# A change to a kernel

A Trainium2 kernel in raw Bass. Each change is traced through the code before it is run; then its result is given, and at the end why.

## The inputs

From the reference program:

~~~python
D_MODEL = 1024
BATCH = 1
SEQ = 256
DEPTH = 2
CHUNK = 64
D_HEAD = 64
QBLOCK = 128
ROPE_THETA = 10000.0
EPS = 1e-6
A_HEADS = 4
A_DV = 2 * D_HEAD
B_HEADS = 8
B_LOOKBACK = 8
B_BAND = (B_LOOKBACK + 1) * CHUNK
B_MAX_REL = 256
B_REL_SIZE = CHUNK + B_MAX_REL
C_HEADS = 4
C_DV = 2 * D_HEAD
N_BRANCH = 3
D_FF = 2816
A_QK = A_HEADS * 2 * D_HEAD
A_V = A_HEADS * A_DV
B_QKV = B_HEADS * D_HEAD
C_QK = C_HEADS * D_HEAD
C_V = C_HEADS * C_DV
SPLITS = (A_QK, A_QK, A_V, B_QKV, B_QKV, B_QKV, C_QK, C_QK, C_V, C_V, N_BRANCH * D_MODEL)
IN_COLS = sum(SPLITS)
DEPTH_2 = 1
GRID_W = 64
CTX_LEN = 256
D_MIX = D_MODEL
F_WIDTH = D_MIX // 4
N_FGROUPS = 4
FGROUP_DIM = F_WIDTH // N_FGROUPS
SSD_WIDTH = D_MIX - F_WIDTH
SSD_HEAD_DIM = 64
SSD_HEADS = SSD_WIDTH // SSD_HEAD_DIM
SSD_GROUPS = 4
HEADS_PER_GROUP = SSD_HEADS // SSD_GROUPS
D_STATE = 128
BC_WIDTH = SSD_GROUPS * D_STATE
CONV_DIM = SSD_WIDTH + 2 * BC_WIDTH
D_CONV = 7
CHUNK_2 = 128
XBC_OFF = F_WIDTH + SSD_WIDTH
def setup_inputs(seed=0):
    out = dict(first_inputs(seed))
    for name, value in second_inputs(seed + 1).items():
        if name != "x":
            out[name + "_2"] = value
    return out
def setup_inputs(seed=0):
    import zlib
    import numpy as np
    out = dict(_drawn_inputs(seed))
    spreads = {}
    factors = {'ffn1_norm': 3.332,
     'a_q_norm': 4.504,
     'a_k_norm': 4.52,
     'a_lambda_q1': 4.159,
     'a_subln': 4.328,
     'b_q_norm': 8.0,
     'b_k_norm': 8.0,
     'c_out_norm': 16.975,
     'ffn2_norm': 4.953,
     'b_ada_2': 13.679,
     'g_post_mix_2': 23.712,
     'g_post_ffn_2': 23.832,
     'conv_b_2': 46.529,
     'd_skip_2': 46.222,
     'g_ssd_2': 23.336,
     'a_lambda_q2': 3.685,
     'b_rel_bias': 3.731,
     'ctx_2': 8.0,
     'c_ctx_2': 7.156,
     'g_pre_mix_2': 7.481,
     'g_pre_ffn_2': 6.224,
     'a_log_2': 3.793}
    for name, (base, spread) in spreads.items():
        noise = np.random.default_rng([zlib.crc32(name.encode()), seed]).standard_normal(out[name].shape)
        drawn = base * np.exp(spread * noise) if base else spread * noise
        out[name] = __import__('jax').numpy.asarray(drawn.astype(out[name].dtype))
    for name, factor in factors.items():
        out[name] = (out[name] * factor).astype(out[name].dtype)
    return out
~~~

## The kernel

This version passes the check below. Parts that the changes do not touch are left out, as marked.

~~~python
import math
from contextlib import ExitStack
import numpy as np
import concourse.bass as bass
from concourse import mybir
F32 = mybir.dt.float32
F32R = mybir.dt.float32r
ALU = mybir.AluOpType
ACT = mybir.ActivationFunctionType
AX = mybir.AxisListType
P = 128
D = 1024
KT = D // P
S = 256
ST = S // P
DEPTH = 2
# ... lines 17 to 22 left out
SLAB = BLK * P
FFN_SLABS = 3 * FI
NGRP = 9
PROJ0 = FFN_SLABS
GATE0 = PROJ0 + 2 * NGRP
NGATE = 12
BR0 = GATE0 + NGATE
WOUT0 = BR0 + 6
FFN20 = WOUT0 + 4
LAYER_SLABS = FFN20 + FFN_SLABS
WIN20 = 0
WIN2_SLABS = 12
WOUT20 = WIN20 + WIN2_SLABS
FFN30 = WOUT20 + 4
BLOCK2_SLABS = FFN30 + FFN_SLABS
N_SLABS = DEPTH * LAYER_SLABS + BLOCK2_SLABS
NS = 5
# ... lines 40 to 47 stand in the diff
    for g in range(N_SLABS):
        order.append((False, g))
        l, pos = divmod(g, LAYER_SLABS)
# ... lines 51 to 57 stand in the diff
    return order
STREAM = weight_stream()
PLACE = {g: i for i, (is_ada, g) in enumerate(STREAM) if not is_ada}
ADA_PLACE = {a: i for i, (is_ada, a) in enumerate(STREAM) if is_ada}
SPLITS = {g: sum(1 for h in range(g + 1) if PLACE[h] % NS == PLACE[g] % NS) for g in PLACE}
def at_least(eng, sem, n):
    if n > 0:
        eng.wait_ge(sem, n)
# ... lines 66 to 69 left out
        self.eng, self.sem, self.n = eng, sem, 0
    def done(self, ins):
        self.n += 1
        ins.then_inc(self.sem, 1)
        self.eng.wait_ge(self.sem, self.n)
# ... lines 75 to 99 left out
RB = 258
def build_program(nc, t):
    ctx = ExitStack()
    base = [1280]
    def at(name, shape, dtype, offset):
        return nc.alloc_sbuf_tensor_at(name, shape, dtype, offset=offset)
    def sb(name, shape, dtype=F32):
        size = 4 * int(np.prod(shape[1:]))
        base[0] += (size + 31) // 32 * 32
        return at(name, shape, dtype, base[0] - (size + 31) // 32 * 32)
# ... lines 110 to 113 left out
    assert ring0 % 256 == 0
    raw = sb("raw", [P, NS, SLAB])
    wlo = at("wlo", [P, NS, SLAB], F32R, ring0)
    whi = sb("whi", [P, NS, SLAB], F32R)
    xT = sb("xT", [P, KT, S])
    gains_all = sb("gains_all", [P, 3 * DEPTH * KT])
    hhi0 = operand_base()
    hhi = sb("hhi", [P, KT, S], F32R)
    hlo = sb("hlo", [P, KT, S], F32R)
    ident = sb("ident", [P, P])
# ... lines 124 to 129 stand in the diff
    t_gate = at("t_gate", [P, 512], F32, f0)
    t_up = at("t_up", [P, 512], F32, f0 + 2048)
# ... lines 132 to 139 left out
    rscale = sb("rscale", [P, RB])
    g0 = operand_base()
    gate_sig = sb("gate_sig", [P, 3 * KT, S])
    relbias = at("relbias", [P, BH, S], F32, g0 + 4 * 2 * KT * S)
    a0 = base[0]
    qkA = sb("qkA", [P, ST, 2, 512])
# ... lines 146 to 148 left out
    b0 = base[0]
    qkB = sb("qkB", [P, ST, 2, 512])
    y_b = at("y_b", [P, ST, 512], F32, b0)
    c0 = base[0]
    qkC = sb("qkC", [P, ST, 2, 256])
    t0 = base[0]
    tmp = sb("tmp", [P, 2, 1024])
    score0 = at("score0", [P, 8, P], F32, t0 + 4096)
    sq = at("sq", [P, KT, S], F32, t0)
    for first in (hhi0, g0, a0, c0, t0, base[0]):
        assert first % 256 == 192, first
    hid_hi, hid_lo = ([at(f"hid_{part}{b}", [P, 2, S], F32R, at_b + 2048 * j) for b, at_b in enumerate((c0, base[0]))]
                      for j, part in enumerate(("hi", "lo")))
    qkT = sb("qkT", [P, 8, S])
    sqB = at("sqB", [P, 2, 1024], F32, base[0])
    pT = sb("pT", [P, 16, P])
# ... lines 165 to 168 left out
    assert v0 % 256 == 192
    h1hi = sb("h1hi", [P, KT, S], F32R)
    h1lo = sb("h1lo", [P, KT, S], F32R)
    vA, vB, vC, gC = (at(name, [P, ST, 512], F32, hhi0 + 4096 * j) for j, name in enumerate(("vA", "vB", "vC", "gC")))
    m_hi = at("m_hi", [P, KT, S], F32R, hhi0)
    m_lo = at("m_lo", [P, KT, S], F32R, hhi0 + 8192)
    pv = sb("pv", [P, PVN])
    rope_cos = sb("rope_cos", [P, ST, HD])
    rope_sin = sb("rope_sin", [P, ST, HD])
    cosg = sb("cosg", [P, ST, 2, HD])
    sing = sb("sing", [P, ST, 2, HD])
    decay = sb("decay", [P, CH, S])
    small = sb("small", [P, 256])
    assert base[0] <= 229344, base[0]
    spare = [g0]
    def over(name, shape, dtype=F32):
        size = 4 * int(np.prod(shape[1:]))
        spare[0] += size
        return at(name, shape, dtype, spare[0] - size)
# ... lines 188 to 192 left out
    spare[0] = (spare[0] + 31) // 32 * 32
    seg = over("seg", [P, 2, 2, 3, P])
    assert spare[0] <= a0
    yw = at("yw", [P, XC, S], F32, spare[0] - 6144)
# ... lines 197 to 202 left out
    spare[0] = a0
# ... lines 204 to 212 left out
    d0 = spare[0]
# ... lines 214 to 219 left out
    hs0 = spare[0]
# ... lines 221 to 224 left out
    assert spare[0] <= 229344, spare[0]
# ... lines 226 to 231 stand in the diff
        return small2[:, sm_at[0] - n:sm_at[0]]
# ... lines 233 to 239 left out
    ps = ctx.enter_context(nc.psum_tensor("ps", [P, 8, 512], F32))
    ps_flat = ps[:, :, :].rearrange("p b n -> p (b n)")
    def sem(name):
        return ctx.enter_context(nc.semaphore(name))
# ... lines 244 to 247 left out
    const_landed = sem("const_landed")
# ... lines 249 to 260 left out
        sem(n) for n in ("gate_scaled", "gate_evac", "sig_ready", "hid_ready", "hid_hi_ready", "hid_lo_ready"))
# ... lines 262 to 265 left out
    att_free = sem("att_free")
# ... lines 267 to 277 left out
    act_step = sem("act_step")
# ... lines 279 to 285 stand in the diff
    dtT_ready, dt_tok_done = sem("dtT_ready"), sem("dt_tok_done")
# ... lines 287 to 291 left out
    sums_done, tail_exp_ready = sem("sums_done"), sem("tail_exp_ready")
# ... lines 293 to 299 left out
    NATT = 17
    TA, SA1, SA0, TB, WA, PVA, SB1, SB0, TC, WB1, PVB1, WB0, PVB0, SC, PVC, TYAB, TYC = range(NATT)
    def slab_used(eng, g):
# ... lines 303 to 308 stand in the diff
        else:
            slab_used(eng, BLOCK2_0 + WIN20 + c // 2)
# ... lines 311 to 314 left out
    def _(sp):
# ... lines 316 to 319 left out
        def load(g):
            while loaded[0] <= PLACE[g]:
# ... lines 322 to 325 left out
                sp.dma_start(raw[:, slot, :], t["w"][i]).then_inc(landed[slot], 16)
                loaded[0] += 1
        for l in range(DEPTH):
            first = l * LAYER_SLABS
            for pos in range(LAYER_SLABS):
                if pos == PROJ0 - 6:
                    at_least(sp, y_ready, 3 * l)
                    sp.dma_start(pv[:, :], t["pv"][l]).then_inc(pv_landed, 16)
                if pos == PROJ0 + 2:
                    at_least(sp, br_evac, 6 * l)
                    sp.dma_start(relbias[:, :, :], t["relbias"][l]).then_inc(bias_landed, 16)
                if l == DEPTH - 1 and pos == FFN20 + 8:
                    sp.wait_ge(m_ready, 2 * DEPTH)
                    for dst, src in ((ctxT, "ctx"), (dft_tok, "dft_tok"), (dft_chan, "dft_chan"), (tri, "tri"), (pc, "pc")):
                        sp.dma_start(dst.ap(), t[src]).then_inc(tables_landed, 16)
                load(first + pos)
        for pos in range(BLOCK2_SLABS):
            load(BLOCK2_0 + pos)
# ... lines 344 to 348 left out
    def _(pool):
        step = Steps(pool, pool_step)
        def cut_lo(g):
            slot = PLACE[g] % NS
            pool.wait_ge(hi_done[slot], SPLITS[g])
            pool.tensor_tensor(wlo[:, slot, :], raw[:, slot, :], whi[:, slot, :].bitcast(F32),
                               ALU.subtract).then_inc(lo_done[slot], 1)
        for n in range(NF3):
            for j in range(1, 4):
                pool.wait_ge(sq_ready, 4 * n + j + 1)
                ins = pool.tensor_tensor(sq[:, 0:2, :], sq[:, 0:2, :], sq[:, 2 * j:2 * j + 2, :], ALU.add)
# ... lines 360 to 366 left out
        for pos in range(WIN20 + 2, WOUT20):
            cut_lo(BLOCK2_0 + pos)
            for c in (2 * (pos - WIN20 - 3), 2 * (pos - WIN20 - 3) + 1):
# ... lines 370 to 376 left out
        for pos in range(WOUT20, FFN30 + 2):
            cut_lo(BLOCK2_0 + pos)
    @block.scalar
    def _(act):
        step = Steps(act, act_step)
        def cut_hi(g):
            if g >= N_SLABS:
                return
            slot = PLACE[g] % NS
            act.wait_ge(landed[slot], 16 * (PLACE[g] // NS + 1))
            act.activation(whi[:, slot, :], raw[:, slot, :], ACT.Copy).then_inc(hi_done[slot], 1)
# ... lines 388 to 397 left out
        def sigmoid(v):
# ... lines 399 to 404 stand in the diff
            act.activation(rsq0[:, 0:width], rsq0[:, 0:width], ACT.Exp, scale=-0.5).then_inc(rsq_ready, 1)
        def ffn(g0, f):
# ... lines 407 to 409 left out
            def hidden_hi(i):
# ... lines 411 to 413 left out
                act.activation(hid_hi[i % 2][:, :, :], t_hid[:, :], ACT.Copy).then_inc(hid_hi_ready, 1)
# ... lines 415 to 426 left out
        act.dma_start(cvec[:, :], t["cvec"]).then_inc(cvec_landed, 16)
        act.dma_start(ones[:, :], t["ones"]).then_inc(ones_landed, 16)
        for dst, src in ((ident, "ident"), (rope_cos, "rope_cos"),
                         (rope_sin, "rope_sin"), (decay, "decay")):
            act.dma_start(dst.ap(), t[src]).then_inc(const_landed, 16)
# ... lines 432 to 436 left out
        for l in range(DEPTH):
# ... lines 438 to 445 left out
            if l == 0:
                act.wait_ge(c_low, 1)
                sigmoid(csilu[:, :]).then_inc(c_sig, 1)
# ... lines 449 to 461 left out
            def group(g):
# ... lines 463 to 475 left out
            def evacuate(stage, dst, banks):
                act.wait_ge(att_full, l * NATT + stage + 1)
                act.activation(dst, ps_flat[:, 2048:2048 + banks], ACT.Copy).then_inc(att_free, 1)
# ... lines 479 to 497 left out
            group(2)
            cut_hi(m + 8)
            cut_hi(m + 9)
            group(3)
# ... lines 502 to 504 left out
            group(4)
# ... lines 506 to 509 left out
            group(5)
# ... lines 511 to 513 left out
            group(6)
# ... lines 515 to 517 left out
            group(7)
# ... lines 519 to 521 left out
            group(8)
# ... lines 523 to 555 left out
            act.wait_ge(att_full, l * NATT + TYAB + 1)
            act.activation(yT_hi[:, 0:8, :], ps_flat[:, 2048:4096], ACT.Copy).then_inc(yT_hi_ready, 1)
# ... lines 558 to 561 left out
            gate_exp(11)
            cut_hi(m + 34)
# ... lines 564 to 569 stand in the diff
                act.wait_ge(m_ready, 2 * l + half + 1)
                act.activation(m_hi[:, 4 * half:4 * half + 4, :], merged[:, 4 * half:4 * half + 4, :],
                               ACT.Copy).then_inc(m_hi_ready, 1)
# ... lines 573 to 575 left out
            split_piece(n + 2, 0)
            split_piece(n + 2, 1)
# ... lines 578 to 583 stand in the diff
            ffn(m, 2 * l + 1)
        act.wait_ge(tables_landed, 16 * 5)
# ... lines 586 to 590 left out
        b2 = BLOCK2_0
# ... lines 592 to 594 left out
        cut_hi(b2 + WIN20 + 2)
        rsqrt2(0, 512)
        for k in range(KT):
            act.wait_ge(h32_ready, k + 2)
            act.activation(hx_hi[:, k, :], h32[:, k, :], ACT.Copy).then_inc(hx_hi_ready, 1)
# ... lines 600 to 603 left out
        for p in range(WIN2_SLABS):
            for c in (2 * p, 2 * p + 1):
                if 1 <= c <= NCONV:
                    conv_exps(c - 1)
# ... lines 608 to 614 stand in the diff
            if p == 3:
                act.wait_ge(dt_u, 1)
                act.activation(dln, dabs, ACT.Ln).then_inc(dt_ln, 1)
        act.wait_ge(sums_done, 1)
        act.activation(tail_exp, ps[:, 6, 128:224], ACT.Exp).then_inc(tail_exp_ready, 1)
        act.wait_ge(dft1_done, 1)
        act.activation(w1[:, :, :], ps_flat[:, 0:1024], ACT.Copy).then_inc(w1_ready, 1)
        act.wait_ge(z_low, 1)
        sigmoid(zex[:, :, :]).then_inc(z_sig, 1)
        for j in range(10):
            act.wait_ge(tok_done, j + 1)
            dst = xs_tok[:, :, j * P:(j + 1) * P] if j < XC else b_tok[:, :, (j - XC) * P:(j - XC + 1) * P]
            act.activation(dst, ps[:, 4 + j % 2, :].rearrange("p (t n) -> p t n", n=P), ACT.Copy).then_inc(tok_ready, 1)
        act.wait_ge(dft2_done, 1)
        act.activation(ycat[:, 0:2, :], ps[:, 2, :], ACT.Copy).then_inc(dft_ready, 1)
        act.wait_ge(states_done, 2)
        for k in range(8):
            act.wait_ge(bc_done, k + 1)
            if k >= 2:
                act.wait_ge(y_step, k - 1)
# ... lines 635 to 642 stand in the diff
        act.wait_ge(dft_ready, 1)
        act.activation(hhi[:, 0:2, :], ycat[:, 0:2, :], ACT.Copy).then_inc(ycat_hi_ready, 1)
        rsqrt2(1, S)
        for j in range(1, 4):
            act.wait_ge(y_normed, j)
            act.activation(hhi[:, 2 * j:2 * j + 2, :], ycat[:, 2 * j:2 * j + 2, :], ACT.Copy).then_inc(ycat_hi_ready, 1)
        cut_hi(b2 + WOUT20 + 4)
        cut_hi(b2 + WOUT20 + 5)
        for j in range(4):
            slab_used(act, b2 + WOUT20 + j)
            act.activation(sq[:, 2 * j:2 * j + 2, :], ps[:, 4 + j, :], ACT.Square).then_inc(sq2_ready, 1)
        rsqrt2(2, S)
        cut_hi(b2 + FFN30 + 2)
# ... lines 656 to 659 left out
        for j in range(4):
            act.wait_ge(gx_ready, j + 1)
            act.activation(hhi[:, 2 * j:2 * j + 2, :], gx[:, j % 2, :], ACT.Copy).then_inc(h_hi_ready, 1)
        cut_hi(b2 + FFN30 + 3)
        ffn(b2 + FFN30, 2 * DEPTH)
        for j in range(4):
            if j < 3:
                act.wait_ge(acc_done, 3 * 2 * DEPTH + j + 1)
            else:
                slab_used(act, b2 + FFN30 + FFN_SLABS - 1)
# ... lines 670 to 672 left out
    def _(pe):
        def weights(g):
# ... lines 675 to 689 stand in the diff
            pe.matmul(out, w_lo, hi, start=False, stop=False, skip_group_check=skip)
            return pe.matmul(out, w_hi, lo, start=False, stop=stop, skip_group_check=skip)
        def token_sums(n, token_major):
            bank = 6 if token_major else 7
# ... lines 694 to 696 left out
            for k in range(2):
                ins = pe.matmul(ps[:, bank, 0:S], ones[:, :], sq[:, k, :], start=(k == 0), stop=(k == 1))
            if token_major:
                for tt in range(ST):
                    for k in range(2):
                        ins = pe.matmul(ps[:, bank, S + tt:S + tt + 1], sq[:, k, tt * P:(tt + 1) * P],
                                        ones[:, 0:1], start=(k == 0), stop=(k == 1))
            ins.then_inc(ssum_done, 1)
        def ffn(g0, f, n, h_hi, h_lo):
            def chunk(g, bank):
                slot = weights(g)
                for c in range(2):
                    for k in range(KT):
                        ins = block3(ps[:, bank, c * S:(c + 1) * S], slot, c * KT + k, h_hi[:, k, :],
# ... lines 711 to 722 left out
            at_least(pe, gate_evac, f * FI)
            at_least(pe, hid_ready, f * FI)
            for j in range(4):
                pe.wait_ge(h_lo_ready, 4 * n + j + 1)
                for half in range(2):
                    slot = weights(g0 + half) if j == 0 else PLACE[g0 + half] % NS
                    for c in range(2):
                        for k in (2 * j, 2 * j + 1):
                            ins = block3(ps[:, 4 + half, c * S:(c + 1) * S], slot, c * KT + k, h_hi[:, k, :], h_lo[:, k, :],
# ... lines 732 to 737 stand in the diff
                if i >= 2:
                    pe.wait_ge(gate_evac, f * FI + i - 1)
                elif f in (1, 3):
                    pe.wait_ge(mods_evac, f // 2 + 1)
# ... lines 742 to 758 left out
        for l in range(DEPTH):
# ... lines 760 to 762 left out
            def group(g):
                if g >= 2:
                    pe.wait_ge(proj_evac, NGRP * l + g - 1)
                for half in range(2):
                    slot = weights(m + PROJ0 + 2 * g + half)
                    for kk in range(4):
                        k = 4 * half + kk
                        if g == 0 and kk % 2 == 0:
                            pe.wait_ge(h_lo_ready, 4 * (n + 1) + k // 2 + 1)
                        w_hi, w_lo = (w[:, slot, kk * 512:(kk + 1) * 512] for w in (whi, wlo))
# ... lines 773 to 781 left out
            def stage(k):
                at_least(pe, att_free, l * NATT + k)
            def transposes(k, tiles):
                for j, tile in enumerate(tiles):
                    ins = pe.transpose(ps_flat[:, 2048 + j * P:2048 + (j + 1) * P], tile, ident[:, :])
# ... lines 787 to 796 left out
            def gate_slab(k):
                bank = (k + 2) % 4
# ... lines 799 to 802 left out
                slot = weights(m + GATE0 + k)
                for c in range(2):
                    for kk in range(KT):
# ... lines 806 to 821 left out
            if l == 0:
                pe.wait_ge(const_landed, 64)
# ... lines 824 to 836 left out
            group(8)
# ... lines 838 to 896 left out
            stage(TYAB)
            pe.wait_ge(y_ready, 3 * l + 2)
            transposes(TYAB, [y[:, tt, c * P:(c + 1) * P] for y in (y_a, y_b) for c in range(4) for tt in range(ST)])
            gate_slab(10)
# ... lines 901 to 912 stand in the diff
                    stage(NATT)
                if q >= 2:
                    pe.wait_ge(br_evac, 6 * l + q - 1)
                slot = weights(m + BR0 + q)
                for mm in range(4):
                    c = (q % 2) * 1024 + mm * S
                    for k in range(4):
                        kk = 4 * (q // 2) + k
                        ins = block3(ps_flat[:, c:c + S], slot, mm * 4 + k, yT_hi[:, kk, :], yT_lo[:, kk, :],
                                     start=(k == 0), stop=(k == 3))
                ins.then_inc(used[slot], 1)
            def wout(q, half):
                slot = weights(m + WOUT0 + q) if half == 0 else PLACE[m + WOUT0 + q] % NS
                pe.wait_ge(m_lo_ready, 2 * l + half + 1)
                for c in range(2):
                    for k in range(4 * half, 4 * half + 4):
                        ins = block3(ps[:, q, c * S:(c + 1) * S], slot, c * KT + k, m_hi[:, k, :],
# ... lines 930 to 944 stand in the diff
        def sums2(k, count, bank, src, waits):
            for j in range(count):
                if j % (count // len(waits)) == 0:
                    pe.wait_ge(sq2_ready, waits[j // (count // len(waits))])
                ins = pe.matmul(ps[:, bank, 0:src.shape[2]], ones[:, :], src[:, j, :],
                                start=(j == 0), stop=(j == count - 1))
            ins.then_inc(sum2_done, 1)
        pe.wait_ge(tables_landed, 16 * 5)
        pe.wait_ge(hid_ready, 2 * DEPTH * FI)
        sums2(0, KT, 3, sq2[:, :, :], [1])
        def projection(c):
            width = 512 if c <= 10 else S
            slot = weights(BLOCK2_0 + WIN20 + c // 2)
# ... lines 958 to 975 left out
        LE, GE, GT, LT = (tri[:, j, :] for j in range(4))
# ... lines 977 to 983 stand in the diff
                    ins = pe.transpose(ps[:, 5, 24 * j:24 * j + 24], dtT[0:24, j * P:(j + 1) * P], ident[0:24, 0:24])
                ins.then_inc(dt_tok_done, 1)
            if c == 10:
# ... lines 987 to 992 left out
                for q, terms in enumerate(sums):
                    for j, (lhs, rhs) in enumerate(terms):
# ... lines 995 to 1000 stand in the diff
                ins = pe.matmul(ps[:, tt, ch * S:(ch + 1) * S], ycat[:, ch, tt * P:(tt + 1) * P], dft_chan[:, :, :],
                                start=True, stop=True)
        ins.then_inc(dft1_done, 1)
        for j in range(10):
# ... lines 1005 to 1008 left out
            for q in range(4):
                ins = pe.transpose(ps[:, 4 + j % 2, q * P:(q + 1) * P], src[:, q * P:(q + 1) * P], ident[:, :])
# ... lines 1011 to 1020 left out
        pe.wait_ge(tail_exp_ready, 1)
        pe.wait_ge(mods_evac, DEPTH + 1)
# ... lines 1023 to 1027 left out
        def state(d, g, tiles):
            bank, col = tiles[0] + 2 * d + g // 2, (g % 2) * S
            pairs = tiles[1]
            for j, (lhs, rhs) in enumerate(pairs):
                ins = pe.matmul(ps[:, bank, col:col + 192], lhs[:, g * P:(g + 1) * P], rhs[:, g * 192:(g + 1) * 192],
# ... lines 1033 to 1046 left out
        ins.then_inc(states_done, 1)
        def decay_sums(k):
# ... lines 1049 to 1054 stand in the diff
                ins = pe.matmul(ps[:, 6 + d, 0:3 * P], ones[:, :], rows, start=True, stop=True)
            ins.then_inc(bc_done, 1)
        pe.wait_ge(h1_ready, 1)
        decay_sums(0)
# ... lines 1059 to 1064 stand in the diff
            for j in range(3):
# ... lines 1066 to 1068 left out
                for d in range(2):
                    carried = hstate[:, d, (tt if d == 0 else 1 - tt), cols]
# ... lines 1071 to 1076 stand in the diff
            for c in range(2):
# ... lines 1078 to 1086 left out
        ffn(BLOCK2_0 + FFN30, 2 * DEPTH, NF3, hhi, hlo)
        sums2(4, KT, 6, sq[:, :, :], [13, 14, 15, 16])
    @block.vector
    def _(dve):
        step = Steps(dve, dve_step)
        done = step.done
        def tt_(out, a, b, op):
            return dve.tensor_tensor(out, a, b, op)
        def newton(v, r0, s, out):
            done(tt_(s, r0, r0, ALU.mult))
            done(tt_(s, s, v, ALU.mult))
            done(dve.tensor_scalar(s, s, -0.5, 1.5, ALU.mult, ALU.add))
            return tt_(out, r0, s, ALU.mult)
        def cut_lo(g):
# ... lines 1101 to 1104 left out
            tt_(wlo[:, slot, :], raw[:, slot, :], whi[:, slot, :].bitcast(F32), ALU.subtract).then_inc(lo_done[slot], 1)
        def token_scale(n, width):
            bank = 6 if width == RB else 7
            dve.wait_ge(ssum_done, n + 1)
            dve.tensor_scalar(var[:, 0:width], ps[:, bank, 0:width], 1.0 / D, EPS, ALU.mult, ALU.add)\
               .then_inc(var_ready, 1)
# ... lines 1111 to 1120 stand in the diff
                ins = dve.scalar_tensor_tensor(h1lo[:, k, :], xT[:, k, :], gains_all[:, n * KT + k:n * KT + k + 1],
                                               h1hi[:, k, :].bitcast(F32), ALU.mult, ALU.subtract)
# ... lines 1123 to 1132 left out
        def add_ffn(g0, f):
            def update(j):
# ... lines 1135 to 1139 left out
                dve.scalar_tensor_tensor(x2, ps[:, j, :], 0.5, x2, ALU.mult, ALU.add).then_inc(x_ready, 1)
            return update
        def ffn(g0, f):
            r2b = rscale[:, 0:S].unsqueeze(1).to_broadcast([P, 2, S])
            pair = "p (a b) -> p a b"
            def gate(i):
                bank = 4 + 2 * (i % 2)
                slab_used(dve, g0 + 3 * i - 1 if i else g0)
                tt_(t_gate[:, :].rearrange(pair, a=2), ps[:, bank, :].rearrange(pair, a=2), r2b, ALU.mult)\
# ... lines 1149 to 1152 left out
            def up(i):
                bank = 5 + 2 * (i % 2)
# ... lines 1155 to 1157 left out
                tt_(t_hid[:, :], ps[:, bank, :], t_up[:, :], ALU.mult).then_inc(hid_ready, 1)
# ... lines 1159 to 1179 left out
        dve.tensor_scalar(csilu[:, :], cvec[:, :], LOWEST, None, ALU.max).then_inc(c_low, 1)
# ... lines 1181 to 1184 left out
        for l in range(DEPTH):
# ... lines 1186 to 1190 left out
            cut_lo(m + 3)
# ... lines 1192 to 1198 stand in the diff
            cut_lo(m + 2)
# ... lines 1200 to 1204 left out
            dve.wait_ge(const_landed, 64)
# ... lines 1206 to 1210 left out
            dve.tensor_reduce(lam_v, prod, AX.X, ALU.add).then_inc(lam_ready, 1)
# ... lines 1212 to 1222 left out
            done(tt_(lam, lam, lam_init, ALU.add))
            def small_rsqrt(k, width, scale):
                dve.wait_ge(step.sem, step.n)
                dve.tensor_scalar(small[:, 0:width], small[:, 0:width], scale, EPS, ALU.mult, ALU.add)\
# ... lines 1227 to 1230 left out
            def head_norm(k, qk, squares):
# ... lines 1232 to 1234 left out
                done(dve.tensor_reduce(small[:, 0:32], squares[:, :, :].rearrange("p a (h d) -> p (a h) d", d=HD), AX.X, ALU.add))
                small_rsqrt(k, 32, 1.0 / HD)
                done(tt_(heads, heads, small[:, 96:128].unsqueeze(2).to_broadcast([P, 32, HD]), ALU.mult))
            def rope(qk, tt, heads, cos, sin):
# ... lines 1239 to 1249 left out
                return tt_(x4, a4, b4, ALU.add)
# ... lines 1251 to 1270 left out
            def score_max(k, stage, score, keys, bias):
                dve.wait_ge(att_full, l * NATT + stage + 1)
# ... lines 1273 to 1277 left out
                ins.then_inc(att_free, 1)
                dve.wait_ge(att_free, l * NATT + stage + 1)
# ... lines 1280 to 1331 left out
            dve.wait_ge(att_free, l * NATT + PVA + 1)
# ... lines 1333 to 1341 left out
            def b_out(stage, tt, r):
                dve.wait_ge(att_full, l * NATT + stage + 1)
                split_h = "p (j c d) -> p j c d"
                inv = small[:, r:r + 8].rearrange("p (c j) -> p j c", c=2).unsqueeze(3).to_broadcast([P, 4, 2, HD])
                tt_(y_b[:, tt, :].rearrange(split_h, j=4, c=2), ps[:, 4, :].rearrange(split_h, j=4, c=2),
                    inv, ALU.mult).then_inc(att_free, 1)
# ... lines 1348 to 1363 left out
            dve.wait_ge(att_full, l * NATT + SC + 1)
# ... lines 1365 to 1370 left out
            ins.then_inc(att_free, 1)
# ... lines 1372 to 1374 left out
            dve.wait_ge(att_free, l * NATT + PVC + 1)
# ... lines 1376 to 1381 left out
            def transposed_lo(j, a, b):
                dve.wait_ge(yT_hi_ready, 2 * l + j + 1)
                tt_(yT_lo[:, a:b, :].rearrange("p a b -> p (a b)"), ps_flat[:, 2048:2048 + (b - a) * S],
                    yT_hi[:, a:b, :].rearrange("p a b -> p (a b)").bitcast(F32), ALU.subtract)\
                    .then_inc(att_free, 1)
# ... lines 1387 to 1393 left out
            for q in range(6):
                branch, half = q // 2, q % 2
                slab_used(dve, m + BR0 - PROJ0 + q)
# ... lines 1397 to 1401 left out
                else:
                    tt_(g, part, g, ALU.mult).then_inc(br_evac, 1)
                    dve.wait_ge(br_evac, 6 * l + q + 1)
                    ins = tt_(mg, mg, g, ALU.add)
# ... lines 1406 to 1420 left out
            wout0 = l * LAYER_SLABS + WOUT0
            def add_mixer(j):
                slab_used(dve, wout0 + j)
                x2 = xT[:, 2 * j:2 * j + 2, :].rearrange("p a b -> p (a b)")
                tt_(x2, x2, ps[:, j, :], ALU.add).then_inc(x_ready, 1)
# ... lines 1426 to 1434 left out
            add_mixer(3)
# ... lines 1436 to 1443 stand in the diff
            update(j)
# ... lines 1445 to 1447 left out
        def norm2_start(k, bank, width, channels):
            dve.wait_ge(sum2_done, k + 1)
            dve.tensor_scalar(var2[:, 0:width], ps[:, bank, 0:width], 1.0 / channels, EPS, ALU.mult, ALU.add)\
# ... lines 1451 to 1454 left out
        def norm2(k, bank, width, channels):
            norm2_start(k, bank, width, channels)
            norm2_end(k, width)
        def normalise(first, last):
            for k in range(first, last):
                for v, src in enumerate((xT, ctxT)):
                    ins = tt_(h32[:, k, v * S:(v + 1) * S], src[:, k, :], r2[:, v * S:(v + 1) * S], ALU.mult)
            done(ins)
# ... lines 1463 to 1471 stand in the diff
        done(dve.tensor_scalar(amix, mods[:, KT:2 * KT, :], 1.0, None, ALU.add))
        done(tt_(amix, amix, vec2("g_pre_mix").unsqueeze(2).to_broadcast([P, KT, 2]), ALU.mult))
        for k in range(KT):
            for v in range(2):
                h = h32[:, k, v * S:(v + 1) * S]
                ins = dve.tensor_scalar(h, h, amix[:, k, v:v + 1], mods[:, k, v:v + 1], ALU.mult, ALU.add)
# ... lines 1478 to 1482 left out
        def conv(j):
# ... lines 1484 to 1489 left out
            done(dve.tensor_scalar(dst[:, 0:width], src[:, 0:width], conv_w[:, j, half:half + 1], conv_b[:, j:j + 1],
                                   ALU.mult, ALU.add))
            x_src, x_dst = (v[:, 0:S].rearrange("p (r n) -> p r n", n=ROW) for v in (src, dst))
            for d in (-3, -2, -1, 1, 2, 3):
# ... lines 1494 to 1496 left out
                ins = dve.scalar_tensor_tensor(to, x_src[:, :, lo + d:ROW + hi + d], w, to, ALU.mult, ALU.add)
                if width == 512:
                    to = dst[:, S + lo:512 + hi]
                    ins = dve.scalar_tensor_tensor(to, src[:, S + lo + d:512 + hi + d], w, to, ALU.mult, ALU.add)
# ... lines 1501 to 1507 left out
        for j in range(NCONV):
            conv(j)
            if j == 2:
                dve.wait_ge(dt_tok_done, 1)
                done(tt_(dv.rearrange("p (t n) -> p t n", n=24), ps[:, 5, 0:96].rearrange("p (t n) -> p t n", n=24),
                         vec2("dt_bias").unsqueeze(1).to_broadcast([P, 4, 24]), ALU.add))
                dve.scalar_tensor_tensor(dabs, dv, -1.0, dv, ALU.mult, ALU.max).then_inc(dt_abs, 1)
            if j == 4:
                dve.wait_ge(dt_exp, 1)
                dve.tensor_scalar(dabs, du, 1.0, None, ALU.add).then_inc(dt_u, 1)
            if j == 6:
                dve.wait_ge(dt_ln, 1)
                done(dve.tensor_scalar(dabs, dabs, -1.0, None, ALU.add))
                done(dve.tensor_scalar(dt_, dabs, 0.0, None, ALU.is_equal))
                tt_(dabs, dabs, dt_, ALU.add)
                done(tt_(dln, dln, dt_, ALU.add))
# ... lines 1524 to 1526 left out
                done(dve.scalar_tensor_tensor(dt_, dv, 0.0, dln, ALU.max, ALU.add))
                dve.wait_ge(a_exp, 1)
# ... lines 1529 to 1535 stand in the diff
        done(tt_(ycat[:, 2:, :], ycat[:, 2:, :], zex[:, :, :], ALU.mult))
        dve.wait_ge(sums_done, 1)
        dve.wait_ge(tail_exp_ready, 1)
# ... lines 1539 to 1561 left out
        def state_of(bank):
            return ps[:, bank:bank + 2, :].rearrange("p b (g n) -> p (b g) n", n=S)[:, :, 0:192]
# ... lines 1564 to 1572 left out
        for d in range(2):
            ins = tt_(by_group(hstate[:, d, 1, :]), by_group(hstate[:, d, 1, :]), state_of(4 + 2 * d), ALU.add)
# ... lines 1575 to 1604 left out
        for j in range(XC // 2):
            for m in (2 * j, 2 * j + 1):
                ins = dve.scalar_tensor_tensor(yw[:, m, :], xs_t[:, m, 0:S], vec2("d_skip")[:, m:m + 1],
                                               ps_flat[:, m * S:(m + 1) * S], ALU.mult, ALU.add)
            done(ins)
            y2 = ycat[:, 2 * j + 2:2 * j + 4, :]
# ... lines 1611 to 1617 stand in the diff
        done(tt_(gffn, mods[:, 5 * KT:6 * KT, 0], vec2("g_post_ffn"), ALU.mult))
        norm2_end(1, S)
# ... lines 1620 to 1632 left out
        def gated_add(banks, gate, signal):
            for j in range(4):
# ... lines 1635 to 1639 left out
                tt_(x2, x2, gated[:, 2 * j:2 * j + 2, :], ALU.add).then_inc(signal, 1)
# ... lines 1641 to 1649 left out
        for j in range(4):
# ... lines 1651 to 1656 left out
            for c in range(2):
                k = 2 * j + c
                g_ = gx[:, j % 2, c * S:(c + 1) * S]
                ins = dve.tensor_scalar(g_, g_, affn[:, k:k + 1], mods[:, 3 * KT + k, 0:1], ALU.mult, ALU.add)
# ... lines 1661 to 1664 left out
        cut_lo(BLOCK2_0 + FFN30 + 2)
        cut_lo(BLOCK2_0 + FFN30 + 3)
        ffn(BLOCK2_0 + FFN30, 2 * DEPTH)
# ... lines 1668 to 1670 left out
def slab_blocks(w, chunks_first=True):
    k, m = w.shape[0] // P, w.shape[1] // P
    b = w.reshape(k, P, m, P)
    order = (1, 2, 0, 3) if chunks_first else (1, 0, 2, 3)
    return b.transpose(order).reshape(P, k * m // BLK, SLAB).transpose(1, 0, 2)
def ffn_stream(gate, up, down):
    g, u = slab_blocks(gate), slab_blocks(up)
    d = slab_blocks(down, chunks_first=False)
# ... lines 1679 to 1683 left out
def wide_slabs(w):
    return list(w.reshape(2, 4, P, 512).transpose(0, 2, 1, 3).reshape(2, P, SLAB))
def cols_on_partitions(v):
    return v.reshape(-1, P).T
def layer_stream(a, l):
# ... lines 1689 to 1691 left out
    for name in ("aq", "ak", "bq", "bk", "av", "cqk", "bv", "cv", "cg"):
        out += wide_slabs(w[:, start[name]:start[name] + 512])
    out += list(slab_blocks(w[:, 4608:]))
    for name in ("w_branch_a", "w_branch_b", "w_branch_c"):
        out += list(slab_blocks(a[name][l]))
    out += list(slab_blocks(a["w_out"][l]))
    out += ffn_stream(a["ffn2_w_gate"][l], a["ffn2_w_up"][l], a["ffn2_w_down"][l])
    assert len(out) == LAYER_SLABS
    return out
def block2_stream(a):
# ... lines 1702 to 1705 left out
    out = list(slab_blocks(cols))
    out += list(slab_blocks(a["w_out_2"][0]))
    out += ffn_stream(a["w_gate_2"][0], a["w_up_2"][0], a["w_down_2"][0])
    assert len(out) == BLOCK2_SLABS
    return out
def lay_out(a):
    f = np.float32
    out = {"x": a["x"][0].T.reshape(KT, P, S).transpose(1, 0, 2)}
    slabs = []
# ... lines 1715 to 1721 stand in the diff
    swap = np.r_[HD // 2:HD, 0:HD // 2]
    rows = []
    for l in range(DEPTH):
# ... lines 1725 to 1730 left out
    out["pv"] = np.broadcast_to(np.stack(rows)[:, None, :], (DEPTH, P, PVN))
# ... lines 1732 to 1749 left out
    row, col = np.arange(P)[:, None], np.arange(P)[None, :]
    out["tri"] = np.stack([row <= col, row >= col, row > col, row < col], axis=1).astype(f)
    rep = lambda v: np.broadcast_to(v.reshape(1, -1), (P, v.size))
    out["cvec"] = np.stack([cols_on_partitions(a["c_2"][0]), cols_on_partitions(a["c_ctx_2"])], axis=2).reshape(P, -1)
# ... lines 1754 to 1759 left out
    out["ident"] = np.eye(P, dtype=f)
# ... lines 1761 to 1775 left out
~~~

## The check

Each version is built for the chip and then run in the instruction-level simulator with its race detector on. The run must end, and the outputs must be finite and agree with the reference within bounds. A version can fail by a data race, a semaphore race, a deadlock, NaN or inf, wrong values, a read of memory that it has not written, or a refusal by the build. The simulator fills memory that was never written with NaN and refuses most reads of bytes that still belong to an earlier tile.

## Change 1, to the kernel above

~~~diff
--- before.py
+++ after.py
@@ -40,8 +40,9 @@
 BLOCK2_0 = DEPTH * LAYER_SLABS
 NF3 = 3 * DEPTH
 N_ADA = 24
-ADA_LAYER = 6
-ADA_AT = (GATE0 + 11, GATE0 + 11, BR0 + 2, BR0 + 5, WOUT0 + 1, WOUT0 + 2)
+ADA_LAYER = 4
+ADA_AT = (GATE0 + 11, BR0 + 2, BR0 + 5, WOUT0 + 2)
+ADA_AT2 = tuple(range(WIN2_SLABS)) + 4 * (WIN2_SLABS - 1,)
 def weight_stream():
     order = []
     ada = 0
@@ -51,7 +52,7 @@
         if l < DEPTH:
             count = ADA_AT.count(pos)
         else:
-            count = int(g - BLOCK2_0 < WIN2_SLABS)
+            count = ADA_AT2.count(g - BLOCK2_0)
         order += [(True, ada + i) for i in range(count)]
         ada += count
     assert ada == N_ADA
@@ -124,6 +125,8 @@
     ones = sb("ones", [P, P])
     cvec = sb("cvec", [P, 2 * KT])
     csilu = sb("csilu", [P, 2 * KT])
+    c_pad = sb("c_pad", [P, KT, 32])
+    sel = sb("sel", [P, 2])
     mods_raw = sb("mods_raw", [P, 2 * N_ADA, 2])
     f0 = base[0]
     base[0] += 8192
@@ -226,6 +229,9 @@
     hx_hi = at("hx_hi", [P, KT, 512], F32R, hhi0)
     xs_tok = at("xs_tok", [P, 4, 768], F32, hhi0)
     w1 = at("w1", [P, ST, 512], F32, hhi0 + 12288)
+    ada_rows = [at(f"ada_rows{j}", [P, 2, 512], F32, first)
+                for j, first in enumerate((b0 + 4096, spare[0]))]
+    assert spare[0] + 4096 <= 229344
     sm_at = [0]
     def part2(n):
         sm_at[0] += n
@@ -279,7 +285,7 @@
     tables_landed = sem("tables_landed")
     c_low, c_sig, c_ready = sem("c_low"), sem("c_sig"), sem("c_ready")
     z_low, z_sig = sem("z_low"), sem("z_sig")
-    mods_evac = sem("mods_evac")
+    mods_evac, mods_summed, rows_evac = sem("mods_evac"), sem("mods_summed"), sem("rows_evac")
     sq2_ready, sum2_done, var2_ready, rsq2_ready = (sem(n) for n in ("sq2_ready", "sum2_done", "var2_ready", "rsq2_ready"))
     h32_ready, hx_hi_ready, hx_lo_ready = sem("h32_ready"), sem("hx_hi_ready"), sem("hx_lo_ready")
     proj2_done = sem("proj2_done")
@@ -303,6 +309,8 @@
         eng.wait_ge(used[PLACE[g] % NS], PLACE[g] // NS + 1)
     def ada_used(eng, a):
         eng.wait_ge(used[ADA_PLACE[a] % NS], ADA_PLACE[a] // NS + 1)
+    def ada_row(group):
+        return ada_rows[int(group >= 2 * DEPTH)][:, group % 2, :]
     def wait_chunk(eng, c):
         if c % 2 == 0 and c < 22:
             eng.wait_ge(proj2_done, c // 2 + 1)
@@ -399,6 +407,11 @@
             step.done(act.activation(v, v, ACT.Exp, scale=-1.0))
             step.done(act.activation(v, v, ACT.Ln, bias=1.0))
             return act.activation(v, v, ACT.Exp, scale=-1.0)
+        def ada_evacuate(group, bank):
+            ada_used(act, 2 * group + 1)
+            if group >= 2:
+                act.wait_ge(mods_summed, group - 1)
+            act.activation(ada_row(group), ps[:, bank, :], ACT.Copy).then_inc(rows_evac, 1)
         def token_rsqrt(n, width):
             act.wait_ge(var_ready, n + 1)
             step.done(act.activation(rsq0[:, 0:width], var[:, 0:width], ACT.Ln))
@@ -564,6 +577,7 @@
             cut_hi(m + 35)
             act.wait_ge(att_full, l * NATT + TYC + 1)
             act.activation(yT_hi[:, 8:12, :], ps_flat[:, 2048:3072], ACT.Copy).then_inc(yT_hi_ready, 1)
+            ada_evacuate(2 * l, 6)
             cut_hi(m + 36)
             cut_hi(m + 37)
             for half in range(2):
@@ -578,6 +592,7 @@
             cut_hi(m + 1)
             split_piece(n + 2, 2)
             split_piece(n + 2, 3)
+            ada_evacuate(2 * l + 1, 7)
             cut_hi(m + 2)
             cut_hi(m + 3)
             token_rsqrt(n + 2, S)
@@ -608,7 +623,10 @@
                 elif 15 <= c < 23:
                     wait_chunk(act, c)
                     act.activation(ycat[:, c - 15, :], ps[:, c % 4, 0:S], ACT.Copy).then_inc(uz_evac, 1)
-            cut_hi(b2 + WIN20 + p + 3)
+            if 3 <= p + 2 < WIN2_SLABS:
+                cut_hi(b2 + WIN20 + p + 2)
+            if p % 2 == 1:
+                ada_evacuate(2 * DEPTH + p // 2, 7)
             if p == 2:
                 act.wait_ge(dt_abs, 1)
                 act.activation(du, dabs, ACT.Exp, scale=-1.0).then_inc(dt_exp, 1)
@@ -635,8 +653,10 @@
             for bank, dst, signal in ((6, ce, ce_exp), (4, seg, seg_exp)):
                 act.activation(dst[:, k % 2, :, :, :].rearrange("p d h n -> p d (h n)"), ps[:, bank:bank + 2, 0:384],
                                ACT.Exp).then_inc(signal, 1)
-            if k == 0:
-                cut_hi(b2 + WOUT20 + 3)
+            if k in (3, 7):
+                ada_evacuate(10 + k // 4, 3)
+            if k % 2 == 1:
+                cut_hi(b2 + WOUT20 + k // 2)
         for j in range(XC // 2):
             act.wait_ge(y_gated, j + 1)
             act.activation(yw[:, 2 * j:2 * j + 2, :], ycat[:, 2 * j + 2:2 * j + 4, :], ACT.Square).then_inc(sq2_ready, 1)
@@ -675,15 +695,23 @@
             slot = PLACE[g] % NS
             pe.wait_ge(lo_done[slot], SPLITS[g])
             return slot
-        def ada(a, bank, col):
+        def ada(a, bank):
             slot = ADA_PLACE[a] % NS
             pe.wait_ge(landed[slot], 16 * (ADA_PLACE[a] // NS + 1))
-            for c in range(2):
-                for k in range(KT):
-                    b = c * KT + k
-                    ins = pe.matmul(ps[:, bank, col + 2 * c:col + 2 * c + 2], raw[:, slot, b * P:(b + 1) * P],
-                                    csilu[:, 2 * k:2 * k + 2], start=(k == 0), stop=(k == KT - 1))
+            if a % 2 == 0:
+                at_least(pe, rows_evac, a // 2)
+            for kk in range(4):
+                k = 4 * (a % 2) + kk
+                ins = pe.matmul(ps[32 * kk:32 * kk + 32, bank, :], c_pad[:, k, :], raw[:, slot, kk * 512:(kk + 1) * 512],
+                                start=(a % 2 == 0), stop=(a % 2 == 1), tile_position=(0, 32 * kk))
             ins.then_inc(used[slot], 1)
+        def ada_sum(group, bank, col):
+            pe.wait_ge(rows_evac, group + 1)
+            row = ada_row(group)
+            for j in range(4):
+                ins = pe.matmul(ps[:, bank, col + 2 * j:col + 2 * j + 2], row[:, j * P:(j + 1) * P], sel[:, :],
+                                start=True, stop=True)
+            ins.then_inc(mods_summed, 1)
         def block3(out, slot, b, hi, lo, start, stop, skip=False):
             w_hi, w_lo = (w[:, slot, b * P:(b + 1) * P] for w in (whi, wlo))
             pe.matmul(out, w_hi, hi, start=start, stop=False, skip_group_check=skip)
@@ -732,6 +760,10 @@
                                          start=(c == 0 and k == 0), stop=(k == KT - 1), skip=True)
                     if j == 3:
                         ins.then_inc(used[slot], 1)
+            if f in (1, 3):
+                pe.wait_ge(rows_evac, f + 1)
+                ada_sum(f - 1, 7, S)
+                ada_sum(f, 7, S + 8)
             if n < NF3:
                 token_sums(n, False)
             for i in range(1, FI):
@@ -901,12 +933,12 @@
             gate_slab(11)
             stage(TYC)
             pe.wait_ge(c_ready, 1)
-            ada(ADA_LAYER * l, 6, 0)
-            ada(ADA_LAYER * l + 1, 6, 4)
+            pe.wait_ge(att_free, l * NATT + TYAB + 1)
+            ada(ADA_LAYER * l, 6)
             pe.wait_ge(gsig_scaled, NGATE * l + NGATE)
             for q in range(6):
                 if q == 3:
-                    ada(ADA_LAYER * l + 2, 6, 8)
+                    ada(ADA_LAYER * l + 1, 6)
                     pe.wait_ge(y_ready, 3 * l + 3)
                     transposes(TYC, [y_c[:, tt, c * P:(c + 1) * P] for c in range(4) for tt in range(ST)])
                 if q == 4:
@@ -930,15 +962,14 @@
                                      m_lo[:, k, :], start=(c == 0 and k == 0), stop=(k == KT - 1), skip=True)
                 if half == 1:
                     ins.then_inc(used[slot], 1)
-            ada(ADA_LAYER * l + 3, 6, 12)
+            ada(ADA_LAYER * l + 2, 7)
             wout(0, 0)
             wout(1, 0)
             wout(0, 1)
             wout(1, 1)
-            ada(ADA_LAYER * l + 4, 6, 16)
             wout(2, 0)
             wout(2, 1)
-            ada(ADA_LAYER * l + 5, 6, 20)
+            ada(ADA_LAYER * l + 3, 7)
             wout(3, 0)
             wout(3, 1)
             ffn(m + FFN20, 2 * l + 1, n + 2, h1hi, h1lo)
@@ -977,7 +1008,10 @@
         for c in range(23):
             projection(c)
             if c % 2 == 1 or c == 22:
-                ada(2 * ADA_LAYER + c // 2, 7, 4 * (c // 2))
+                p = c // 2
+                if p >= 2 and p % 2 == 0:
+                    ada_sum(2 * DEPTH + p // 2 - 1, 6, S + 8 * (p // 2 - 1))
+                ada(DEPTH * ADA_LAYER + p, 7)
             if c == 2:
                 pe.wait_ge(dtT_ready, 1)
                 for j in range(4):
@@ -995,6 +1029,7 @@
                         ins = pe.matmul(ps[:, 6, 128 + 12 * q:140 + 12 * q], lhs, rhs, start=(j == 0),
                                         stop=(j == len(terms) - 1))
                 ins.then_inc(sums_done, 1)
+        ada_sum(9, 6, S + 8 * 5)
         pe.wait_ge(uz_evac, 8)
         for tt in range(ST):
             for ch in range(2):
@@ -1049,6 +1084,8 @@
             pe.wait_ge(rows_ready, k + 1)
             if k >= 1:
                 pe.wait_ge(seg_exp, k)
+            if k == 6:
+                ada_sum(10, 4, 3 * P)
             for d, between in enumerate((GT, LT)):
                 rows = dA_rows[:, k % 2, d, :, :]
                 pe.matmul(ps[:, 4 + d, 0:3 * P], between, rows, start=True, stop=True)
@@ -1059,6 +1096,8 @@
         pe.wait_ge(xdt_ready, 1)
         for k in range(8):
             tt, g = k // NG, k % NG
+            if k % 2 == 0:
+                ada(20 + k // 2, 3)
             if k < 7:
                 decay_sums(k + 1)
             pe.wait_ge(factors_ready, k + 1)
@@ -1071,6 +1110,7 @@
                     pe.matmul(out, carried, ce[:, k % 2, d, j, :], start=(d == 0), stop=False)
                     ins = pe.matmul(out, xdt[:, tt, d, cols], seg[:, k % 2, d, j, :], start=False, stop=(d == 1))
             ins.then_inc(y_step, 1)
+        ada_sum(11, 4, 3 * P + 8)
         sums2(1, XC, 3, yw[:, :, :], [2, 3, 4])
         for q in range(4):
             slot = weights(BLOCK2_0 + WOUT20 + q)
@@ -1111,10 +1151,10 @@
             dve.wait_ge(rsq_ready, n + 1)
             newton(var[:, 0:width], rsq0[:, 0:width], rsq1[:, 0:width], rscale[:, 0:width]).then_inc(r_ready, 1)
             dve.wait_ge(r_ready, n + 1)
-        def mods_out(first, slabs, bank):
-            ada_used(dve, first // 2 + slabs - 1)
-            dve.tensor_copy(mods_raw[:, first:first + 2 * slabs, :],
-                            ps[:, bank, 0:4 * slabs].rearrange("p (m v) -> p m v", v=2)).then_inc(mods_evac, 1)
+        def mods_out(group, count, bank, col):
+            dve.wait_ge(mods_summed, group + count)
+            dve.tensor_copy(mods_raw[:, 4 * group:4 * (group + count), :],
+                            ps[:, bank, col:col + 8 * count].rearrange("p (m v) -> p m v", v=2)).then_inc(mods_evac, 1)
         def low(n, j):
             dve.wait_ge(h_hi_ready, 4 * n + j + 1)
             for k in (2 * j, 2 * j + 1):
@@ -1192,7 +1232,13 @@
             token_scale(n, S)
             if l == 0:
                 dve.wait_ge(c_sig, 1)
-                tt_(csilu[:, :], csilu[:, :], cvec[:, :], ALU.mult).then_inc(c_ready, 1)
+                done(dve.memset(c_pad[:, :, :], 0.0))
+                tt_(c_pad[:, :, 0:2], csilu[:, :].rearrange("p (k v) -> p k v", v=2),
+                    cvec[:, :].rearrange("p (k v) -> p k v", v=2), ALU.mult)
+                dve.wait_ge(const_landed, 64)
+                done(tt_(sel[:, :], ident[:, 0:2], ident[:, 32:34], ALU.add))
+                done(tt_(sel[:, :], sel[:, :], ident[:, 64:66], ALU.add))
+                tt_(sel[:, :], sel[:, :], ident[:, 96:98], ALU.add).then_inc(c_ready, 1)
             ffn(m, 2 * l)
             split(n + 1, add_ffn(m, 2 * l))
             m += PROJ0
@@ -1436,8 +1482,8 @@
             low(n + 2, 3)
             cut_lo(m + 2)
             cut_lo(m + 3)
-            mods_out(2 * ADA_LAYER * l, ADA_LAYER, 6)
             token_scale(n + 2, S)
+            mods_out(2 * l, 2, 7, S)
             ffn(m, 2 * l + 1)
         update = add_ffn(DEPTH * LAYER_SLABS - FFN_SLABS, 2 * DEPTH - 1)
         for j in range(4):
@@ -1463,9 +1509,9 @@
         b_ada = vec2("b_ada").unsqueeze(2).to_broadcast([P, 6 * KT, 2])
         def modulation(first, last):
             m = slice(first, last)
-            dve.wait_ge(mods_evac, DEPTH + int(last > 3 * KT))
+            dve.wait_ge(mods_evac, DEPTH + (2 if last > 2 * KT else 0))
             done(tt_(mods[:, m, :], mods_raw[:, m, :], b_ada[:, m, :], ALU.add))
-        modulation(0, 3 * KT)
+        modulation(0, 2 * KT)
         norm2_start(0, 3, 512, D)
         norm2_end(0, 512)
         normalise(0, 8)
@@ -1529,7 +1575,7 @@
                 dve.scalar_tensor_tensor(dA.rearrange("p (t n) -> p t n", n=24), dt_.rearrange("p (t n) -> p t n", n=24),
                                          -1.0, aexp.unsqueeze(1).to_broadcast([P, 4, 24]), ALU.mult, ALU.mult)\
                    .then_inc(dA_ready, 1)
-        mods_out(4 * ADA_LAYER, 2 * ADA_LAYER, 7)
+        mods_out(2 * DEPTH, 6, 6, S)
         dve.wait_ge(uz_evac, 8)
         dve.tensor_scalar(zex[:, :, :], ycat[:, 2:, :], LOWEST, None, ALU.max).then_inc(z_low, 1)
         dve.wait_ge(z_sig, 1)
@@ -1611,7 +1657,8 @@
             tt_(y2, y2, yw[:, 2 * j:2 * j + 2, :], ALU.mult).then_inc(y_gated, 1)
         dve.wait_ge(y_gated, XC // 2)
         norm2_start(1, 3, S, 768)
-        modulation(3 * KT, 6 * KT)
+        mods_out(10, 2, 4, 3 * P)
+        modulation(2 * KT, 6 * KT)
         done(dve.tensor_scalar(affn, mods[:, 4 * KT:5 * KT, 0], 1.0, None, ALU.add))
         tt_(affn, affn, vec2("g_pre_ffn"), ALU.mult)
         tt_(gmix, mods[:, 2 * KT:3 * KT, 0], vec2("g_post_mix"), ALU.mult)
@@ -1715,7 +1762,7 @@
     for l in range(DEPTH):
         slabs += layer_stream(a, l)
     slabs += block2_stream(a)
-    ada = slab_blocks(a["w_ada_2"][0])
+    ada = sum((wide_slabs(a["w_ada_2"][0][:, 512 * g:512 * (g + 1)]) for g in range(N_ADA // 2)), [])
     out["w"] = np.stack([ada[i] if is_ada else slabs[i] for is_ada, i in STREAM])
     out["gains"] = np.concatenate([cols_on_partitions(a[name][l]) for l in range(DEPTH)
                                    for name in ("ffn1_norm", "mix_norm", "ffn2_norm")], axis=1)
~~~

### Trace

**1. Hunks in order.**
- `ADA_LAYER = 4`, `ADA_AT`, `ADA_AT2`: the order of modulation slabs in the weight ring.
- `c_pad` (1024 B) and `sel` (32 B) in SBUF. `ada_rows[0]` at `b0 + 4096`, `ada_rows[1]` at `spare[0]`.
- Semaphores `mods_summed` and `rows_evac`; helper `ada_row`.
- ScalarE: `ada_evacuate` in layers (banks 6, 7), in the `p` loop (bank 7) and in the `k` loop (bank 3). `cut_hi` moves.
- TensorE: `ada` writes four 32-row column tiles; `ada_sum` writes bank 7 (layers), bank 6 (`S + 8*...`) and bank 4 (`3 * P`).
- VectorE: `mods_out(group, count, bank, col)`, construction of `c_pad` and `sel`, `modulation` split at `2 * KT`.
- Host: `ada` is built from `wide_slabs`.

**2. Is the slab order consistent?** Layers give 2 × 4 = 8 slabs. `ADA_AT2` gives 12 + 4 = 16. The total is 24, as `N_ADA` asserts. TensorE uses `4l` after gate slab 11, `4l+1` at `q == 3` (after BR0+2), `4l+2` after BR0+5 and `4l+3` after WOUT0+2. This matches `ADA_AT`. In block 2, `ada(8 + p)` follows slab p, and 20 to 23 follow slab 11.

**3. Arithmetic.** A wide slab holds four K tiles of 512 columns. Tile kk of slab `a` uses `c_pad[:, 4*(a%2)+kk, :]`, M = 32, output at partitions 32kk. The even slab has `start`, the odd one accumulates. The Trainium skill says a start clears the bank only on the quadrants written, so the four quadrants are independent. `sel` has ones at rows v, 32+v, 64+v and 96+v, so `ada_sum` adds the four partials. Column block j of group g lands at `mods_raw[:, 4g+j, :]`. Values are right. The unused rows come from zeros of the `memset`.

**4. Are `c_pad` and `sel` ready?** `ident` is guarded by `dve.wait_ge(const_landed, 64)`. The first two adds on `sel` each go through `done`. The last increments `c_ready`, which TensorE awaits before its first `ada`.

**5. Space.** `c_pad` and `sel` take 1056 bytes before alignment, and `ada_rows[1]` takes 4096 more past `spare[0]`. Lines 132 to 139 and 165 to 168 and `PVN` are not printed, so the total cannot be formed. The asserts decide it.

**6. Can the tables DMA overwrite `ada_rows[0]`?** The region is the second half of `qkB`; `y_b` covers only the first 4096 bytes. In layer 1 the table DMAs come after `load(FFN20+7)`, whose slot belonged to FFN20+2. That slab is used at i = 1, after both `ada_sum` calls in `ffn`. Closed by program order on TensorE and the ring's reuse.

**7. Layers, semaphore values.** For l = 0: `ada(0)` and `ada(1)` fill bank 6, `ada_evacuate(0, 6)` sets `rows_evac` 1. `ada(2)` waits for 1 and writes bank 7, `ada(3)` finishes it, evacuation sets 2. `ffn` with f = 1 waits for 2, then sums into bank 7 columns 256 to 271. `token_sums` follows in columns 0 to 255 of bank 7, and VectorE reads after `ssum_done`. The next write of bank 7 waits `mods_evac` 1. For l = 1 the values are 3, 4 and `mods_summed` 4. No cycle.

**8. Block 2, the `p` loop.** At p = 1 ScalarE waits for ada 9 and evacuates group 4 (`rows_evac` 5). At p = 2 TensorE does `ada_sum(4, 6, 256)`, then `ada(10)`. At p = 11 ScalarE evacuates group 9 after ada 19 and sets `rows_evac` 10. Row reuse: group 6 waits `mods_summed` 5, set at p = 2. Slab 3 sits six places after slab 0 and reuses ada 8's slot, freed at c = 1. The later cut (p + 2) now follows more `conv_exps`, while Pool's chunk work follows `cut_lo`; the deciding lines 370 to 376 are left out, and nothing is concluded from them.

**9. Tail, banks 3 and 4.** `ada(22)` waits `rows_evac` 11, set at ScalarE k = 3, which needs only TensorE k = 2. `ada_sum(10, 4, 384)` comes after `pe.wait_ge(seg_exp, k)`, so ScalarE's read of bank 4 has ended. `ada_sum(11)` waits for 12, which orders bank 3 before `sums2(1, XC, 3, ...)`. W0 to W3 reuse the slots of ada 19, 20, 21 and 22, used before ScalarE cuts at k = 1, 3, 5 and 7. `mods_out(10, 2, 4, 3 * P)` precedes `norm2_end(1, S)` and the low halves on VectorE, though the WOUT waits on TensorE are not printed.

**10. Bank 6 in block 2.** At c = 10 TensorE writes the decay sums in `ps[:, 6, 128:...]` and increments `sums_done`. ScalarE reads them only after its whole `p` loop: `act.activation(tail_exp, ps[:, 6, 128:224], ACT.Exp)`. Is that ordered against the new `ada_sum(9, 6, S + 8 * 5)`, columns 296 to 303 of the same bank and all quadrants?

TensorE's only wait there is `rows_evac >= 10`, signalled by `ada_evacuate(9, 7)` at p = 11. ScalarE's next instructions are the already satisfied `sums_done` wait and the `tail_exp` read. So one increment releases TensorE's write to bank 6 while ScalarE begins reading bank 6. `tail_exp_ready` is awaited by TensorE only later, before the states. `mods_summed` is not awaited by ScalarE there. Nothing orders the pair in either direction.

The Trainium skill's PSUM page states that two engines in one bank and quadrant collide even on disjoint columns, readers then getting wrong data.

**11. A second pair in the same place.** `mods_out(2 * DEPTH, 6, 6, S)` on VectorE waits only for `mods_summed` 10, then reads bank 6; `tail_exp` may still be reading it on ScalarE. The wait on `tail_exp_ready` comes later in VectorE's program. Reads against reads collide by the same page. Before the change block 2's modulation sums were in bank 7, so neither pair existed.

**12. Weighing.** Arithmetic, ring order and semaphore counts close on the printed lines. The unordered accesses of bank 6 after the projection loop are exposed on the normal schedule, since one signal frees both sides. They touch different columns, so a detector that compares bytes only would let them through; one that watches banks would report them. The forecast is a PSUM bank conflict, with a pass as the main alternative.

Verdict before the run: it fails with a data race (chance of passing: 45 in 100).

### Result

The version failed with a data race.

~~~text
PsumBankConflict: PSUM bank conflict (core 0): PE WRITE(ps) and the earlier Activation READ(ps) both use PSUM bank 6, partitions 0-31, and nothing orders them: the earlier instruction is Activation instruction #793 and engine PE is only synchronized with Activation instructions through #792.
Prior Instruction I-2374 : ACT Activation wait:S[sums_done]>=1 out=[dt.float32@small2_142_set+736:[[1000, 128], [1, 96]]] in=[dt.float32@ps_set+3200:[[4096, 128], [1, 96]], 0, 1, 0] func=ActivationFunctionType.Exp  update:S[tail_exp_ready]++1
Current Instruction I-13662 :  PE Matmult wait:S[rows_evac]>=10 out=[dt.float32@ps_set+3368:[[4096, 128], [1, 2]]] in=[dt.float32@sel_61_set:[[2, 128], [1, 2]], dt.float32@ada_rows1_147_set+512:[[1024, 128], [1, 128]]] start_tensor_calc=True stop_tensor_calc=True tile_size=(128, 128) tile_position=(0, 0) 
~~~

## Trying a fix

Step 10 found this fault: the PE write at `rows_evac` 10 is `ada_sum(9, 6, S + 8 * 5)`, and Activation #793 is the `tail_exp` read of bank 6. TensorE must await `tail_exp_ready`; placed before the sum, this also closes step 11 through `mods_summed` 10.

~~~diff
--- before.py
+++ after.py
@@ -1030,4 +1030,5 @@
                                         stop=(j == len(terms) - 1))
                 ins.then_inc(sums_done, 1)
+        pe.wait_ge(tail_exp_ready, 1)
         ada_sum(9, 6, S + 8 * 5)
         pe.wait_ge(uz_evac, 8)
~~~

TensorE now writes bank 6 only after ScalarE's read, and VectorE's `mods_out` follows through `mods_summed`. The wait closes no cycle: `tail_exp` needs only `sums_done` and the projection loop, already issued. The tail is the remaining risk: `mods_out(10, 2, 4, 3 * P)` must end before the output product writes bank 4, under waits that are not printed. Its place before `norm2_end(1, S)` makes a pass likely. Chance of passing: 79 in 100.

The patched version passed the check.

The pass confirms that the added wait cures the reported conflict; it was not run on a chip. TensorE gives up the overlap of `ada_sum(9, ...)` and the `dft_chan` products with the `tail_exp` read. "TensorE now writes bank 6 only after ScalarE's read" is too wide: `ada_sum` for groups 4 to 8 writes it earlier. Those writes are ordered before the `tail_exp` read because ScalarE's `ada_evacuate(9, 7)` first waits for ada 19, which TensorE issues after them. The forecast's remark on the output product rested on left-out waits.

## Why change 1 failed

The rule that decides is in step 10, from the Trainium skill's page "PSUM — Partial Sum Buffer": two engines may not be unordered in one bank and quadrant, whatever the columns. Before the change, block 2's `ada` wrote bank 7, so none of block 2's modulation sums was in bank 6, which the `tail_exp` read uses. On a chip an overlap would raise `PSUM_COLLISION` and can give wrong reads, by that page; not run there.

The trace in hindsight. Step 10 decided it: it named the pair and the single signal that frees both sides. The result settles step 12's doubt: the detector watches banks, so disjoint columns do not help. Step 11's second pair was not reported by the run. In the patched version it is ordered, because `mods_summed` 10 now follows `tail_exp_ready`. Step 5 left the space total open, and the program was built and run, so its asserts held. Step 6 leans on the ring's reuse, whose waits are left out. Step 8 left the Pool order open, and the passing run met no deadlock there.

To carry over. When a change moves results into a PSUM bank, list every access to that bank on each engine. Check that any two accesses by different engines to the same quadrant, reads included, are ordered one way or the other, even where the columns are disjoint.
